# A change to a kernel

A Trainium2 kernel in raw Bass. Each change is traced through the code before it is run; then its result is given, and at the end why.

## The inputs

From the reference program:

~~~python
D_MODEL = 1024
BATCH = 1
SEQ = 1024
DEPTH = 1
DEC_BATCH = 8
DEC_SEQ = 1
PAST_LEN = 8192
PAGE_SIZE = 128
N_META = 16
RET_HEADS = 4
RET_HEAD_DIM = 128
RET_W = RET_HEADS * RET_HEAD_DIM
CONV_CH = D_MODEL - RET_W
CONV_WIDTH = 31
CHUNK = 128
ROPE_BASE = 10000.0
D_FF = ((8 * D_MODEL // 3 + 255) // 256) * 256
IN_COLS = 4 * RET_W + 2 * CONV_CH
EPS = 1e-6
kernel_name = "hymba_retnet_conformer_decode_step"
_drawn_inputs = setup_inputs
def setup_inputs(seed: int = 0) -> dict:
    key = jax.random.key(seed)
    ks = jax.random.split(key, 20)
    f32 = jnp.float32
    nrm = lambda k, shape, s: jax.random.normal(k, shape, f32) * s
    gain = lambda k: 1.0 + nrm(k, (DEPTH, D_MODEL), 0.05)
    return {
        "x_prompt": nrm(ks[0], (BATCH, SEQ, D_MODEL), 1.0),
        "x_sample": nrm(ks[1], (DEC_BATCH, DEC_SEQ, D_MODEL), 1.0),
        "state_ret": nrm(ks[2], (DEPTH, DEC_BATCH, RET_HEADS, RET_HEAD_DIM, RET_HEAD_DIM), 0.1),
        "state_conv": nrm(ks[3], (DEPTH, DEC_BATCH, CONV_WIDTH - 1, CONV_CH), 0.5),
        "meta_tokens": nrm(ks[4], (N_META, D_MODEL), 1.0),
        "norm_mix_pre": gain(ks[5]),
        "norm_mix_post": gain(ks[6]),
        "norm_ffn_pre": gain(ks[7]),
        "norm_ffn_post": gain(ks[8]),
        "w_in": nrm(ks[9], (DEPTH, D_MODEL, IN_COLS), D_MODEL ** -0.5),
        "conv_w": nrm(ks[10], (DEPTH, CONV_WIDTH, CONV_CH), CONV_WIDTH ** -0.5),
        "conv_b": nrm(ks[11], (DEPTH, CONV_CH), 0.02),
        "conv_ln_g": 1.0 + nrm(ks[12], (DEPTH, CONV_CH), 0.05),
        "conv_ln_b": nrm(ks[13], (DEPTH, CONV_CH), 0.02),
        "w_out": nrm(ks[14], (DEPTH, RET_W + CONV_CH, D_MODEL), (RET_W + CONV_CH) ** -0.5),
        "w_ffn_in": nrm(ks[15], (DEPTH, D_MODEL, 2 * D_FF), D_MODEL ** -0.5),
        "w_ffn_out": nrm(ks[16], (DEPTH, D_FF, D_MODEL), D_FF ** -0.5),
    }
def setup_inputs(seed=0):
    import zlib
    import numpy as np
    out = dict(_drawn_inputs(seed))
    spreads = {}
    factors = {'conv_ln_b': 4.899}
    for name, (base, spread) in spreads.items():
        noise = np.random.default_rng([zlib.crc32(name.encode()), seed]).standard_normal(out[name].shape)
        drawn = base * np.exp(spread * noise) if base else spread * noise
        out[name] = __import__('jax').numpy.asarray(drawn.astype(out[name].dtype))
    for name, factor in factors.items():
        out[name] = (out[name] * factor).astype(out[name].dtype)
    return out
~~~

## The kernel

This version passes the check below. Parts that the changes do not touch are left out, as marked.

~~~python
from contextlib import ExitStack
import concourse.bass as bass
from concourse import mybir
ALU = mybir.AluOpType
ACT = mybir.ActivationFunctionType
AX_X = mybir.AxisListType.X
F32 = mybir.dt.float32
F32R = mybir.dt.float32r
P = 128
D = 1024
SEQ = 1024
META = 16
NS = 8
H = 4
DH = 128
RW = H * DH
CC = D - RW
CT = CC // P
CW = 31
DFF = 2816
KT = D // P
EPS = 1e-6
PAST = 8192
ROPE_BASE = 10000.0
T_IN = META + SEQ + NS
T_OUT = SEQ + NS
TILES = SEQ // P
IN_CHUNKS = [(0, 350), (350, 350), (700, T_IN - 700)]
OC = T_OUT // 3
OUT_CHUNKS = [(i * OC, OC) for i in range(3)]
# ... lines 31 to 33 left out
SLOTS = 4
FRAW = 3
FSLOTS = 6
N_IN = 24
N_OUT = 8
# ... lines 39 to 45 stand in the diff
def gammas():
    return [1.0 - 2.0 ** (-5.0 - h) for h in range(H)]
def build(nc, x_prompt, x_sample, state_ret, state_conv, meta, n_mix_pre, n_mix_post, n_ffn_pre,
# ... lines 49 to 52 left out
    with ctx:
        def at(name, shape, off, dt=F32):
            return nc.alloc_sbuf_tensor_at(name, shape, dt, offset=off)
        def sem(name):
            return ctx.enter_context(nc.semaphore(name))
        A = (nc.sbuf_base + 31) // 32 * 32
        half_in, half_out = KT * T_IN * 4, KT * T_OUT * 4
        B = A + 2 * half_in
        C = B + 2 * half_in
# ... lines 62 to 65 left out
        mix_hi = at("mix_hi", [P, KT, T_OUT], A, F32R)
        mix_lo = at("mix_lo", [P, KT, T_OUT], A + half_out, F32R)
# ... lines 68 to 73 left out
        tile_b = T_IN * 4
        qT = at("qT", [P, H, T_IN], B)
        kT = at("kT", [P, H, T_IN], B + 4 * tile_b)
        vT = at("vT", [P, H, T_IN], B + 8 * tile_b)
        gT = at("gT", [P, H, T_IN], B + 12 * tile_b)
        rope = at("rope", [P, 2, T_IN], B + 12 * tile_b)
# ... lines 80 to 88 stand in the diff
        state_sb = at("state_sb", [P, H, NS, DH], C)
        w_hi = at("w_hi", [P, SLOTS, D], C + SLOTS * 4096, F32R)
        w_lo = at("w_lo", [P, SLOTS, D], C + SLOTS * 4096 + SLOTS * 4096, F32R)
# ... lines 92 to 118 left out
        ys = at("ys", [P, CT, NS], small + 1152)
        ysc = at("ysc", [P, CT, NS], small + 1280)
        st = at("st", [P, 160], small + 1408)
        nhalf = at("nhalf", [P, H], small + 2048)
        osT = at("osT", [P, H, NS], small + 2080)
        ost = at("ost", [H * NS, DH], small + 2208)
        h = [at(f"h{t}", [P, D], DD + 4096 * t if t < 5 else h_late + 4096 * (t - 5)) for t in range(9)]
        ident = t_sm[:, 0:P]
        last_u = R[0:CW - 1, 1].rearrange("p a n -> p (a n)")
        new_u = sqj[0:NS, :, :].rearrange("p a n -> p (a n)")
        ps = ctx.enter_context(nc.psum_tensor("ps", [P, 8, 512], F32))
        ps2 = ps[:, :, :].rearrange("p (a b) n -> p a (b n)", b=2)
# ... lines 131 to 137 left out
        s_whi, s_wlo = sem("w_hi_done"), sem("w_lo_done")
        s_job = sem("in_job_done")
# ... lines 140 to 146 left out
        s_vTt, s_S, s_vtok, s_ktok, s_st, s_O, s_kv, s_R, s_sq, s_red, s_ovar, s_orstd, s_on, s_oT, s_ret, s_rhi, s_rlo = (
            sem(n) for n in ("v_transposed", "scores_done", "v_tok_done", "k_tok_done", "scores_masked", "o_done",
                             "kv_done", "R_done", "o_squared", "o_sumsq", "o_var", "o_rstd", "o_normed",
                             "oT_done", "ret_out", "ret_hi", "ret_lo"))
        s_kcol, s_sgam, s_vb, s_vbd = (sem(n) for n in (
            "k_sample_scaled", "state_decayed", "v_sample_spread", "state_updated"))
        s_rp, s_cpout, s_csout = sem("ret_prompt_out"), sem("conv_prompt_out"), sem("conv_sample_out")
# ... lines 154 to 162 stand in the diff
        s_gains = sem("gains_in")
        s_h_in = [sem(f"h_in{t}") for t in range(9)]
        s_mT, s_mss, s_mvar, s_mr, s_mg, s_h, s_hss, s_hvar, s_hr, s_hs, s_hT, s_fhi, s_flo = (sem(n) for n in (
            "mix_transposed", "mix_sumsq", "mix_var", "mix_rstd", "mix_scaled", "h_done", "h_sumsq", "h_var",
            "h_rstd", "h_scaled", "h_transposed", "xf_hi_done", "xf_lo_done"))
        fraw_in = [sem(f"ffn_raw_in{r}") for r in range(FRAW)]
        f_whi, f_wlo = sem("ffn_w_hi"), sem("ffn_w_lo")
        s_gate, s_up, s_silu, s_prod, s_ahi, s_alo, s_down, s_acc, s_accz = (sem(n) for n in (
# ... lines 171 to 174 left out
        s_yout = sem("y_out")
        block = ctx.enter_context(nc.Block())
        CREDIT_AB = 6
        def in_bank(r, c):
            return (r % 2) * 3 + c
        def three_pass(out, hi, lo, mhi, mlo, first, last):
            nc.tensor.matmul(out, hi, mhi, start=first, stop=False)
# ... lines 182 to 188 stand in the diff
            return META + NS if t == 0 else P
        @block.sync
        def _(sp):
# ... lines 192 to 214 left out
            with sp.Fori(2, 6) as g:
                for r in range(SLOTS):
                    sp.wait_ge(s_wlo, SLOTS * g + r + 1)
                    sp.dma_start(raw[:, r, :].rearrange("p (k n) -> p k n", k=KT),
                                 w_in_v[:, :, bass.ds((g - 2) * RW + r * P, P)]).then_inc(raw_in[r], 16)
            sp.wait_ge(s_wlo, SLOTS + N_IN)
            for i in range(H):
                sp.dma_start(state_sb[:, i], state_ret[0, :, i].rearrange("b d e -> d b e")).then_inc(s_state[i], 16)
            sp.wait_ge(s_smc, 2)
            sp.dma_start(conv_prompt[0, 0], last_u).then_inc(s_cpout, 16)
# ... lines 225 to 241 stand in the diff
            sp.dma_start(gain_fp[:, :], n_ffn_pre[0:1, :].to_broadcast([P, D])).then_inc(s_gains, 16)
            for t in range(5):
                sp.dma_start(h[t][:, :], x_prompt[0, t * P:(t + 1) * P, :]).then_inc(s_h_in[t], 16)
            sp.wait_ge(s_wlo, SLOTS + N_IN + N_OUT)
            with sp.Fori(0, NG) as g:
                for r in range(FSLOTS):
                    sp.wait_ge(f_wlo, FSLOTS * g + r + 1)
                    if r < 4:
                        src = w_gu_v[:, :, bass.ds(g * (2 * P) + (r // 2) * P + (r % 2) * DFF, P)]
                        dst = f_raw[:, r % FRAW, :].rearrange("p (k n) -> p k n", k=KT)
                    else:
                        src = w_ffn_out[0, bass.ds(g * (2 * P) + (r - 4) * P, P), :]
                        dst = f_raw[:, r % FRAW, :]
                    sp.dma_start(dst, src).then_inc(fraw_in[r % FRAW], 16)
            sp.wait_ge(s_up, 6 * NG)
            sp.dma_start(g_last[:, :], n_ffn_post[0:1, :].to_broadcast([P, D])).then_inc(s_glast, 16)
            for t in range(9):
                c0, n = OUT_TILES[t]
                sp.wait_ge(s_y, t + 1)
# ... lines 261 to 267 stand in the diff
        def _(pool):
            g = nc.gpsimd
            def power(dst, src, wait, count, done):
                pool.wait_ge(wait, count)
                g.tensor_tensor(dst, src, nhalf[0:src.shape[0], 0:src.shape[1]], ALU.pow).then_inc(done, 1)
# ... lines 273 to 288 left out
            for j in range(24):
# ... lines 290 to 294 left out
                g.tensor_tensor(sw, sw, rope[:, 1, c0:c0 + n], ALU.mult).then_inc(s_sws, 1)
                pool.wait_ge(s_sws, j + 1)
                pool.wait_ge(s_t1, CREDIT_AB + j + 1)
                g.tensor_tensor(dst, rc[:, j % 2, 0:n], sw, ALU.add).then_inc(s_rot, 1)
                if j % 2:
                    pool_tap(18 + j // 2)
            pool_tap(CW - 1)
            def ln_power(n):
# ... lines 303 to 333 stand in the diff
            def h_power(t):
                n = OUT_TILES[t][1]
                power(st[0:n, 141 + t:142 + t], st[0:n, 132 + t:133 + t], s_hvar, t + 1, s_hr)
# ... lines 337 to 367 left out
        def _(act):
# ... lines 369 to 377 left out
            def x_square(t):
# ... lines 379 to 382 left out
                s.activation(junk0[0:n, :], x_st[0:n, t, :], ACT.Square,
                             accum_out=st[0:n, t:t + 1]).then_inc(s_ss, 1)
            def x_hi(t):
                act.wait_ge(s_xT, t + 1)
                src = ps2[:, t % 4, :].rearrange("p (k n) -> p k n", k=KT)
# ... lines 388 to 390 left out
                else:
                    c0 = META + (t - 1) * P
                    s.copy(xn_hi[:, :, c0:c0 + P], src).then_inc(s_xhi, 1)
            def w_split_hi(n):
                act.wait_ge(raw_in[n % SLOTS], 16 * (n // SLOTS + 1))
                m = n - SLOTS
                if 0 <= m < N_IN - SLOTS:
                    act.wait_ge(s_job, 3 * (m + 1))
# ... lines 399 to 405 stand in the diff
            for t in range(9):
                if t + 2 < 9:
# ... lines 408 to 410 left out
            s.copy(cw[:, :, :], ps[:, 2, 0:CT * (CW + 3)].rearrange("p (a n) -> p a n", a=CT)).then_inc(s_cw, 1)
            for n in range(LEADS):
                w_split_hi(n)
            def tap_product(k):
                w = CW - 1 - k
                win = u[:, 0, META + w:META + w + SEQ]
                if k == 0:
                    act.wait_ge(s_glu, 3)
                    s.activation(cacc[:, 1, :], win, ACT.Identity, bias=cw[:, 0, CW:CW + 1],
                                 scale=cw[:, 0, w:w + 1]).then_inc(s_pprod, 1)
# ... lines 421 to 426 left out
            for un in range(N_IN - SLOTS):
# ... lines 428 to 431 left out
                for c, (c0, n) in enumerate(IN_CHUNKS):
# ... lines 433 to 435 left out
                    src = ps[:, in_bank(un, c), 0:n]
# ... lines 437 to 467 left out
            s.copy(last_u, ps[0:CW - 1, 4, :]).then_inc(s_smc, 1)
            s.copy(new_u, ps[0:NS, 5, :]).then_inc(s_smc, 1)
            s.copy(v_s[:, :, :], ps[0:NS, 2, :].rearrange("p (a n) -> p a n", a=H)).then_inc(s_vs, 1)
            s.copy(ST[0:META, 0], ps[0:META, 0, :].rearrange("p (a n) -> p a n", a=H)).then_inc(s_vm, 1)
            def v_tok(n):
                c0 = META + n * P
# ... lines 474 to 482 stand in the diff
                act.wait_ge(s_nm, n + 1)
                if n >= 2:
# ... lines 485 to 488 left out
                s.activation(yn[0:m, n % 2, :], ps[0:m, y_bank(n), :], ACT.Identity,
                             bias=st[0:m, q + 2:q + 3], scale=st[0:m, q + 1:q + 2]).then_inc(s_yn, 1)
            def y_silu(n):
                m = P if n < TILES else NS
                c0 = META + n * P
                act.wait_ge(s_ynT, n + 1)
                for ct in range(CT):
                    dst = u[:, ct, c0:c0 + P] if n < TILES else ys[:, ct, :]
                    s.activation(dst, ps[:, 7, ct * P:ct * P + m], ACT.Silu,
                                 bias=cw[:, ct, CW + 2:CW + 3], scale=cw[:, ct, CW + 1:CW + 2]).then_inc(s_cs, 1)
            g_silu(1)
            v_tok(0)
            for n in range(TILES):
# ... lines 502 to 509 left out
                    act.wait_ge(s_csout, 32)
                if n >= 1:
# ... lines 512 to 557 stand in the diff
                act.dma_start(h[t][0:n, :], src).then_inc(s_h_in[t], 16)
            def mix_sum(t):
                n = OUT_TILES[t][1]
# ... lines 561 to 565 left out
                s.activation(sq3[0:n, :], ps2[0:n, t % 2, :], ACT.Square,
                             accum_out=st[0:n, 96 + t:97 + t]).then_inc(s_mss, 1)
            def h_sum(t):
# ... lines 569 to 575 left out
                s.activation(sq3[0:n, :], h[t][0:n, :], ACT.Square,
                             accum_out=st[0:n, 123 + t:124 + t]).then_inc(s_hss, 1)
# ... lines 578 to 585 stand in the diff
                    mix_sum(step)
                if 2 <= step < 9 + 2:
# ... lines 588 to 590 left out
            def ffn_hi(slot, raw_slot, count):
                act.wait_ge(fraw_in[raw_slot], count)
                dst = w_hi[:, slot, :] if slot < SLOTS else fx_hi[:, slot - SLOTS, :]
                s.copy(dst, f_raw[:, raw_slot, :]).then_inc(f_whi, 1)
# ... lines 595 to 601 stand in the diff
                    c0, n = OUT_CHUNKS[c]
# ... lines 603 to 606 left out
                    s.copy(act_hi[:, f, c0:c0 + n], prod[:, j % 2, :]).then_inc(s_ahi, 1)
# ... lines 608 to 614 left out
            for t in range(9):
                c0, n = OUT_TILES[t]
                act.wait_ge(s_fT, t + 1)
                s.activation(ps2[0:n, 2 + t % 2, :], ps2[0:n, t % 2, :], ACT.Square,
                             accum_out=st[0:n, 86 + 3 * (t % 2):87 + 3 * (t % 2)]).then_inc(s_fss, 1)
        @block.vector
        def _(dve):
# ... lines 622 to 652 left out
            def w_split_lo(n):
                dve.wait_ge(s_whi, n + 1)
                v.tensor_tensor(w_lo[:, n % SLOTS, :], raw[:, n % SLOTS, :],
                                w_hi[:, n % SLOTS, :].bitcast(F32), ALU.subtract).then_inc(s_wlo, 1)
# ... lines 657 to 755 left out
            def k_tok(n):
                c0 = META + n * P
                v.tensor_tensor(kT[:, :, c0:c0 + P], ps[:, 1, :].rearrange("p (a n) -> p a n", a=H),
                                t_sm[:, C_DECEND:C_DECEND + H].unsqueeze(2).to_broadcast([P, H, DH]),
                                ALU.mult).then_inc(s_ktok, 1)
            def ret_out(n):
                c0 = META + n * P
                dve.wait_ge(s_oT, n + 1)
                dve.wait_ge(s_vg, CREDIT_AB + 12 + (4 if c0 + P <= IN_CHUNKS[1][0] else 8 if c0 + P <= IN_CHUNKS[2][0] else 12))
# ... lines 765 to 771 stand in the diff
            def ln_stats(n):
                m = P if n < TILES else NS
                dve.wait_ge(s_yT, n + 1)
                v.bn_stats(st[0:m, 72:78], ps[0:m, y_bank(n), :]).then_inc(s_bn, 1)
                dve.wait_ge(s_bn, n + 1)
                v.bn_aggr(st[0:m, 78:80], st[0:m, 72:78]).then_inc(s_bna, 1)
# ... lines 778 to 781 left out
                v.tensor_scalar(st[0:m, q:q + 1], st[0:m, 79:80], 1.0, EPS, ALU.mult, ALU.add).then_inc(s_lvar, 1)
            def ln_shift(n):
                m = P if n < TILES else NS
                q = 80 + 3 * (n % 2)
# ... lines 786 to 797 stand in the diff
            k_tok(0)
            gam = gammas()
            for n in range(TILES):
                if n + 1 < TILES:
# ... lines 802 to 814 left out
                for hh in range(H):
                    ins = v.scalar_tensor_tensor(out=R[:, (n + 1) % 2, hh, :], in0=R[:, n % 2, hh, :],
                                                 scalar=gam[hh] ** P, in1=ps[:, 4, hh * DH:(hh + 1) * DH],
                                                 op0=ALU.mult, op1=ALU.add)
                ins.then_inc(s_R, 1)
                dve.wait_ge(s_orstd, n + 1)
                c0 = META + n * P
# ... lines 822 to 831 stand in the diff
                if n >= 1:
# ... lines 833 to 860 stand in the diff
                            ALU.subtract).then_inc(s_oslo, 1)
            def f_split_lo(slot, raw_slot, count):
                dve.wait_ge(f_whi, count)
                hi = w_hi[:, slot, :] if slot < SLOTS else fx_hi[:, slot - SLOTS, :]
                lo = w_lo[:, slot, :] if slot < SLOTS else fx_lo[:, slot - SLOTS, :]
                v.tensor_tensor(lo, f_raw[:, raw_slot, :], hi.bitcast(F32), ALU.subtract).then_inc(f_wlo, 1)
# ... lines 867 to 884 left out
            def h_var(t):
                n = OUT_TILES[t][1]
                dve.wait_ge(s_hss, t + 1)
                v.tensor_scalar(st[0:n, 132 + t:133 + t], st[0:n, 123 + t:124 + t], 1.0 / D, EPS,
                                ALU.mult, ALU.add).then_inc(s_hvar, 1)
            def h_scale(t):
# ... lines 891 to 894 left out
                v.scalar_tensor_tensor(out=h_sc[0:n, t % 3, :], in0=h[t][0:n, :],
                                       scalar=st[0:n, 141 + t:142 + t], in1=gain_fp[0:n, :],
# ... lines 897 to 906 stand in the diff
                if 3 <= step < 9 + 3:
# ... lines 908 to 952 left out
        def _(pe):
            mm = nc.tensor.matmul
            tr = pe.transpose
# ... lines 956 to 977 left out
            def unit(r, c, c0, n, mhi, mlo):
                out = ps[:, in_bank(r, c), 0:n]
                for k in range(KT):
# ... lines 981 to 996 stand in the diff
            project(4, 5, (s_t1, 24), s_vg, IN_CHUNKS, xn_hi, xn_lo, s_job)
            def g_job(j):
                r, (c0, n) = j % H, IN_CHUNKS[j // H]
                if j < H:
                    pe.wait_ge(s_wlo, SLOTS + N_IN - SLOTS + r + 1)
                if j >= 1:
                    pe.wait_ge(s_vg, CREDIT_AB + 12 + j)
# ... lines 1004 to 1064 left out
            def y_tok(n):
# ... lines 1066 to 1076 left out
                for ct in range(CT):
                    src = u[:, ct, META + n * P:META + (n + 1) * P] if n < TILES else ys[:, ct, :]
                    ins = tr(ps[0:m, y_bank(n), ct * P:(ct + 1) * P], src, ident)
                ins.then_inc(s_yT, 1)
            def y_back(n):
                m = P if n < TILES else NS
# ... lines 1083 to 1103 stand in the diff
            kv(ST[:, 1], ST[:, 0], META)
            load_chunk(0)
            for n in range(TILES):
                c = slice(META + n * P, META + (n + 1) * P)
                if n + 1 < TILES:
# ... lines 1109 to 1118 stand in the diff
                    v_spread(2 * n - 2)
                pe.wait_ge(s_st, n + 1)
                pe.wait_ge(s_vtok, n + 1)
                pe.wait_ge(s_R, n + 1)
# ... lines 1123 to 1129 stand in the diff
                    ins = mm(out, qT[:, hh, c], R[:, n % 2, hh, :], start=False, stop=True)
                ins.then_inc(s_O, 1)
# ... lines 1132 to 1139 stand in the diff
                    v_spread(2 * n - 1)
# ... lines 1141 to 1164 stand in the diff
                if t >= 2:
                    pe.wait_ge(s_mg, t - 1)
                for k in range(KT):
                    ins = tr(ps2[0:n, t % 2, k * P:(k + 1) * P], mixT[:, k, c0:c0 + n], ident)
                ins.then_inc(s_mT, 1)
            for step in range(9 + 3):
                if step < 9:
                    mix_back(step)
                t = step - 3
                if t >= 0:
# ... lines 1175 to 1186 stand in the diff
                    c0, n = OUT_CHUNKS[c]
                    pe.wait_ge(f_wlo, FSLOTS * i + FRAW + 2 * f + 2)
                    pe.wait_ge(s_prod, 6 * i + j + 1)
# ... lines 1190 to 1196 stand in the diff
                for j in range(24):
                    c, m = divmod(j, KT)
                    c0, n = OUT_CHUNKS[c]
# ... lines 1200 to 1218 left out
def tables():
# ... lines 1220 to 1223 left out
    scale = float(DH) ** -0.5
# ... lines 1225 to 1259 left out
~~~

## The check

Each version is built for the chip and then run in the instruction-level simulator with its race detector on. The run must end, and the outputs must be finite and agree with the reference within bounds. A version can fail by a data race, a semaphore race, a deadlock, NaN or inf, wrong values, a read of memory that it has not written, or a refusal by the build. The simulator fills memory that was never written with NaN and refuses most reads of bytes that still belong to an earlier tile.

## Change 1, to the kernel above

~~~diff
--- before.py
+++ after.py
@@ -39,7 +39,7 @@
 TAPS = (CT - 1) * CW
 OUT_TILES = [(i * P, P) for i in range(TILES)] + [(SEQ, NS)]
 LN_STEPS = [(0,), (1,), (2,), (3,), (4,), (5,), (6, 7), (8,)]
-RET_SPLITS = [(0, 4), (4, 6), (6, TILES)]
+PAIRS = [(0, 2), (2, 4), (4, 6), (6, TILES)]
 LEADS = 2
 C_DECEND, C_DECMETA, C_EPS = 128, 132, 136
 N_TAB = 140
@@ -80,9 +80,9 @@
         swp = at("swp", [P, 2, 350], B + 14 * tile_b)
         rc = at("rc", [P, 2, 350], B + 15 * tile_b)
         junk0 = at("junk0", [P, D], B + 15 * tile_b)
-        mixT = at("mixT", [P, KT, T_OUT], B)
-        xf_hi = at("xf_hi", [P, KT, T_OUT], B, F32R)
-        xf_lo = at("xf_lo", [P, KT, T_OUT], B + half_out, F32R)
+        mixT = at("mixT", [P, KT, T_OUT], B + 4 * tile_b)
+        xf_lo = at("xf_lo", [P, KT, T_OUT], B + 4 * tile_b, F32R)
+        xf_his = [at(f"xf_hi{i}", [P, KT // 2, T_OUT], B + i * (4 * tile_b + half_out), F32R) for i in range(2)]
         g_last = at("g_last", [P, D], B)
         o_last = at("o_last", [P, 9, D], B + 4096)
         raw = at("raw", [P, SLOTS, D], C)
@@ -154,9 +154,10 @@
         s_yT, s_bn, s_bna, s_lvar, s_lrstd, s_nm, s_yn, s_ynT, s_cs, s_chi, s_clo = (sem(n) for n in (
             "y_transposed", "bn_stats_done", "bn_aggr_done", "ln_var", "ln_rstd", "ln_shift", "y_normed",
             "yn_transposed", "conv_out", "conv_hi", "conv_lo"))
+        s_rsout = [sem(f"ret_sample_out{i}") for i in range(H)]
         s_state = [sem(f"state_in{i}") for i in range(H)]
-        s_rsout, s_os, s_osc, s_osT, s_ossq, s_osvar, s_osr, s_osn, s_osb, s_osg, s_oshi, s_oslo = (
-            sem(n) for n in ("ret_sample_out", "os_done", "os_copied",
+        s_os, s_osc, s_osT, s_ossq, s_osvar, s_osr, s_osn, s_osb, s_osg, s_oshi, s_oslo = (
+            sem(n) for n in ("os_done", "os_copied",
                              "os_transposed", "os_sumsq", "os_var", "os_rstd", "os_normed", "os_back", "os_gated",
                              "os_hi", "os_lo"))
         s_wojob, s_wo = sem("out_job_done"), sem("out_evacuated")
@@ -182,7 +183,7 @@
             nc.tensor.matmul(out, lo, mhi, start=False, stop=False)
             return nc.tensor.matmul(out, hi, mlo, start=False, stop=last)
         def o_bank(n):
-            return 3 + 2 * (n % 2)
+            return 3 + 2 * (n % 2) if n < 4 else 3
         def y_bank(t):
             return 7 if t < 5 else 6
         def rows_of(t):
@@ -225,17 +226,17 @@
             sp.dma_start(conv_sample[0, :, CW - 2, :], new_u).then_inc(s_csout, 16)
             sp.wait_ge(s_vbd, NS)
             for i in range(H):
-                sp.dma_start(ret_sample[0, :, i].rearrange("b d e -> d b e"), state_sb[:, i]).then_inc(s_rsout, 16)
-            sp.wait_ge(s_rsout, H * 16)
-            sp.wait_ge(s_os, 1)
+                sp.dma_start(ret_sample[0, :, i].rearrange("b d e -> d b e"), state_sb[:, i]).then_inc(s_rsout[i], 16)
             for r in range(SLOTS):
+                sp.wait_ge(s_rsout[r], 16)
+                sp.wait_ge(s_os, r + 1)
                 load_unit(r, w_out_v[:, :, r * P:(r + 1) * P], N_IN + r + 1)
             sp.wait_ge(s_R, TILES + 1)
             sp.dma_start(ret_prompt[0, 0].rearrange("h d e -> d h e"), R[:, TILES % 2]).then_inc(s_rp, 16)
             for r in range(SLOTS):
                 load_unit(r, w_out_v[:, :, (SLOTS + r) * P:(SLOTS + r + 1) * P], N_IN + SLOTS + r + 1)
-            sp.wait_ge(s_clo, TILES + 1)
-            sp.wait_ge(s_rlo, len(RET_SPLITS))
+            sp.wait_ge(s_clo, len(PAIRS) + 1)
+            sp.wait_ge(s_rlo, len(PAIRS))
             sp.wait_ge(s_oslo, 1)
             sp.wait_ge(s_rp, 16)
             sp.dma_start(gain_mp[:, :], n_mix_post[0:1, :].to_broadcast([P, D])).then_inc(s_gains, 16)
@@ -261,7 +262,8 @@
                 dst = y_prompt[0, c0:c0 + n, :] if t < TILES else y_sample[:, 0, :]
                 sp.dma_start(dst, o_last[0:n, t, :]).then_inc(s_yout, 16)
             sp.wait_ge(s_yout, 9 * 16)
-            sp.wait_ge(s_rsout, H * 16)
+            for i in range(H):
+                sp.wait_ge(s_rsout[i], 16)
             sp.wait_ge(s_cpout, 16)
             sp.wait_ge(s_csout, 32)
         @block.gpsimd
@@ -303,31 +305,25 @@
                 m = P if n < TILES else NS
                 q = 80 + 3 * (n % 2)
                 power(st[0:m, q + 1:q + 2], st[0:m, q:q + 1], s_lvar, n + 1, s_lrstd)
-            def conv_hi(n):
-                c0, m = OUT_TILES[n]
-                pool.wait_ge(s_cs, CT * (n + 1))
-                src = u[:, :, META + c0:META + c0 + P] if n < TILES else ys[:, :, :]
-                g.tensor_copy(mix_hi[:, H:KT, c0:c0 + m], src).then_inc(s_chi, 1)
+            def conv_lo(i):
+                pool.wait_ge(s_chi, i + 1)
+                c = slice(PAIRS[i][0] * P, PAIRS[i][1] * P) if i < len(PAIRS) else slice(SEQ, T_OUT)
+                src = u[:, :, META + c.start:META + c.stop] if i < len(PAIRS) else ys[:, :, :]
+                g.tensor_tensor(mix_lo[:, H:KT, c], src, mix_hi[:, H:KT, c].bitcast(F32),
+                                ALU.subtract).then_inc(s_clo, 1)
             gam = gammas()
             for hh in range(H):
                 pool.wait_ge(s_state[hh], 16)
                 g.tensor_scalar(state_sb[:, hh], state_sb[:, hh], gam[hh], None, ALU.mult).then_inc(s_sgam, 1)
-            conv_hi_steps = {5: (0, 1), 6: (2, 3, 4), 7: (5, 6)}
             for n in range(TILES):
                 power(st[:, 32:36], st[:, 28:32], s_ovar, n + 1, s_orstd)
-                if n == 7:
-                    power(st[0:H * NS, 61:62], st[0:H * NS, 60:61], s_osvar, 1, s_osr)
-                if n == 5:
-                    pool.wait_ge(s_job, 3 * N_IN)
-                for i, t in enumerate(LN_STEPS[n]):
+                for t in LN_STEPS[n]:
                     ln_power(t)
-                    if n == 6 and i == 0:
-                        conv_hi(2)
-                for t in conv_hi_steps.get(n, ()):
-                    if not (n == 6 and t == 2):
-                        conv_hi(t)
-            conv_hi(7)
-            conv_hi(8)
+                if n >= 5:
+                    conv_lo(n - 5)
+            conv_lo(3)
+            power(st[0:H * NS, 61:62], st[0:H * NS, 60:61], s_osvar, 1, s_osr)
+            conv_lo(4)
             def mix_power(t):
                 n = OUT_TILES[t][1]
                 power(st[0:n, 114 + t:115 + t], st[0:n, 105 + t:106 + t], s_mvar, t + 1, s_mr)
@@ -399,7 +395,7 @@
                 if N_IN - SLOTS <= m < N_IN:
                     act.wait_ge(s_job, 3 * N_IN - SLOTS + m - (N_IN - SLOTS) + 1)
                 elif m >= N_IN:
-                    act.wait_ge(s_wojob, 3 * (m - N_IN + 1))
+                    act.wait_ge(s_wojob, 2 * SLOTS + m - N_IN + 1)
                 s.copy(w_hi[:, n % SLOTS, :], raw[:, n % SLOTS, :]).then_inc(s_whi, 1)
             x_square(0)
             x_square(1)
@@ -474,9 +470,22 @@
                 act.wait_ge(s_vTt, n + 1)
                 s.copy(vT[:, :, c0:c0 + P], ps[:, 0, :].rearrange("p (a n) -> p a n", a=H)).then_inc(s_vtok, 1)
             def ret_hi(i):
-                a, b = RET_SPLITS[i]
+                a, b = PAIRS[i]
                 act.wait_ge(s_ret, b)
                 s.copy(mix_hi[:, 0:H, a * P:b * P], gT[:, :, META + a * P:META + b * P]).then_inc(s_rhi, 1)
+            def conv_hi(i):
+                c = slice(PAIRS[i][0] * P, PAIRS[i][1] * P) if i < len(PAIRS) else slice(SEQ, T_OUT)
+                if i == 0:
+                    act.wait_ge(s_job, 3 * N_IN)
+                act.wait_ge(s_cs, CT * (PAIRS[i][1] if i < len(PAIRS) else TILES + 1))
+                src = u[:, :, META + c.start:META + c.stop] if i < len(PAIRS) else ys[:, :, :]
+                s.copy(mix_hi[:, H:KT, c], src).then_inc(s_chi, 1)
+            def wo_evac(i):
+                c0, w = OUT_CHUNKS[i // SLOTS]
+                if i == 0:
+                    act.wait_ge(s_kv, TILES + 1)
+                act.wait_ge(s_wojob, i + 1)
+                s.copy(mixT[:, i % SLOTS, c0:c0 + w], ps[:, 2 * (i % 2), 0:w]).then_inc(s_wo, 1)
             def y_norm(n):
                 m = P if n < TILES else NS
                 q = 80 + 3 * (n % 2)
@@ -512,46 +521,56 @@
                     act.wait_ge(s_red, n)
                 s.activation(sqj[:, :, :], ps[:, o_bank(n), :].rearrange("p (a n) -> p a n", a=H),
                              ACT.Square).then_inc(s_sq, 1)
-                if n == 5:
-                    act.wait_ge(s_os, 1)
-                    s.copy(osT[:, :, :], ps[:, 7, 0:H * NS].rearrange("p (a n) -> p a n", a=H)).then_inc(s_osc, 1)
-                if n == 7:
-                    act.wait_ge(s_osT, 1)
-                    s.activation(ost[:, :], ps[0:H * NS, 0, 0:P], ACT.Square,
-                                 accum_out=st[0:H * NS, 59:60]).then_inc(s_ossq, 1)
                 y_norm(LN_STEPS[n][0])
                 if n < 5:
                     g_silu(2 * n + 3)
                 if n == 5:
+                    conv_hi(0)
                     ret_hi(0)
                 if n == 6:
+                    conv_hi(1)
                     y_silu(6)
                     y_norm(7)
+                    ret_hi(1)
                     w_split_hi(N_IN)
-                if n == 7:
-                    act.wait_ge(s_osr, 1)
-                    s.activation(ost[:, :], ps[0:H * NS, 0, 0:P], ACT.Copy,
-                                 scale=st[0:H * NS, 61:62]).then_inc(s_osn, 1)
-                    ret_hi(1)
-                    w_split_hi(N_IN + 1)
-                    y_silu(8)
+            conv_hi(2)
+            w_split_hi(N_IN + 1)
+            wo_evac(0)
+            y_silu(8)
             ret_hi(2)
             w_split_hi(N_IN + 2)
+            wo_evac(1)
+            act.wait_ge(s_os, H)
+            s.copy(osT[:, :, :], ps[:, 5, 0:H * NS].rearrange("p (a n) -> p a n", a=H)).then_inc(s_osc, 1)
             w_split_hi(N_IN + 3)
+            wo_evac(2)
+            conv_hi(3)
+            conv_hi(4)
+            act.wait_ge(s_osT, 1)
+            s.activation(ost[:, :], ps[0:H * NS, 5, P:2 * P], ACT.Square,
+                         accum_out=st[0:H * NS, 59:60]).then_inc(s_ossq, 1)
+            wo_evac(3)
+            ret_hi(3)
+            act.wait_ge(s_osr, 1)
+            s.activation(ost[:, :], ps[0:H * NS, 5, P:2 * P], ACT.Copy,
+                         scale=st[0:H * NS, 61:62]).then_inc(s_osn, 1)
+            wo_evac(4)
+            wo_evac(5)
             act.wait_ge(s_osg, 1)
             s.copy(mix_hi[:, 0:H, SEQ:T_OUT], osT[:, :, :]).then_inc(s_oshi, 1)
             def f_split_hi_first(r):
                 act.wait_ge(fraw_in[r % FRAW], 16 * (r // FRAW + 1))
                 act.wait_ge(s_wojob, 3 * (N_OUT - SLOTS + r + 1))
                 s.copy(w_hi[:, r, :], f_raw[:, r % FRAW, :]).then_inc(f_whi, 1)
-            for m in range(N_OUT):
+            for i in range(6, 3 * SLOTS):
+                wo_evac(i)
+                if i >= 2 * SLOTS:
+                    w_split_hi(N_IN + i - SLOTS)
+            for m in range(SLOTS, N_OUT):
                 for c, (c0, w) in enumerate(OUT_CHUNKS):
                     act.wait_ge(s_wojob, 3 * m + c + 1)
                     s.copy(mixT[:, m, c0:c0 + w], ps[:, in_bank(m, c), 0:w]).then_inc(s_wo, 1)
-                if m + SLOTS < N_OUT:
-                    w_split_hi(N_IN + SLOTS + m)
-                else:
-                    f_split_hi_first(m + SLOTS - N_OUT)
+                f_split_hi_first(m + SLOTS - N_OUT)
             for t in range(5, 9):
                 c0, n = OUT_TILES[t]
                 src = x_prompt[0, c0:c0 + n, :] if t < TILES else x_sample[:, 0, :]
@@ -578,8 +597,9 @@
             def xf_split_hi(t):
                 c0, n = OUT_TILES[t]
                 act.wait_ge(s_hT, t + 1)
-                s.copy(xf_hi[:, :, c0:c0 + n],
-                       ps2[:, 2 + t % 2, :].rearrange("p (k n) -> p k n", k=KT)[:, :, 0:n]).then_inc(s_fhi, 1)
+                src = ps2[:, 2 + t % 2, :].rearrange("p (k n) -> p k n", k=KT)
+                for i in range(2):
+                    s.copy(xf_his[i][:, :, c0:c0 + n], src[:, 4 * i:4 * i + 4, 0:n]).then_inc(s_fhi, 1)
             act.wait_ge(s_wlo, SLOTS + N_IN + N_OUT)
             for step in range(9 + 4):
                 if step < 9:
@@ -595,7 +615,7 @@
             def ffn_group(i, last):
                 for r in (4, 5):
                     act.wait_ge(s_down, 24 * i + 24)
-                    act.wait_ge(s_flo, 9)
+                    act.wait_ge(s_flo, 18)
                     ffn_hi(r, r % FRAW, 32 * i + 32)
                 for j in range(6):
                     f, c = divmod(j, 3)
@@ -765,7 +785,7 @@
                 gg = gT[:, :, c0:c0 + P]
                 v.tensor_tensor(gg, ps[:, 1, :].rearrange("p (a n) -> p a n", a=H), gg, ALU.mult).then_inc(s_ret, 1)
             def ret_lo(i):
-                a, b = RET_SPLITS[i]
+                a, b = PAIRS[i]
                 dve.wait_ge(s_rhi, i + 1)
                 v.tensor_tensor(mix_lo[:, 0:H, a * P:b * P], gT[:, :, META + a * P:META + b * P],
                                 mix_hi[:, 0:H, a * P:b * P].bitcast(F32), ALU.subtract).then_inc(s_rlo, 1)
@@ -786,12 +806,6 @@
                 dve.wait_ge(s_lrstd, n + 1)
                 v.tensor_scalar(st[0:m, q + 2:q + 3], st[0:m, 78:79], st[0:m, q + 1:q + 2], -1.0,
                                 ALU.mult, ALU.mult).then_inc(s_nm, 1)
-            def conv_lo(n):
-                dve.wait_ge(s_chi, n + 1)
-                c0, m = OUT_TILES[n]
-                src = u[:, :, META + c0:META + c0 + P] if n < TILES else ys[:, :, :]
-                v.tensor_tensor(mix_lo[:, H:KT, c0:c0 + m], src, mix_hi[:, H:KT, c0:c0 + m].bitcast(F32),
-                                ALU.subtract).then_inc(s_clo, 1)
             dve.wait_ge(s_kv, 1)
             v.tensor_copy(R[:, 0], ps[:, 4, :].rearrange("p (a n) -> p a n", a=H)).then_inc(s_R, 1)
             mask_scores(0)
@@ -822,10 +836,6 @@
                 v.tensor_tensor(qT[:, :, c0:c0 + P], ps[:, o_bank(n), :].rearrange("p (a n) -> p a n", a=H),
                                 st[:, 32:36].unsqueeze(2).to_broadcast([P, H, DH]), ALU.mult).then_inc(s_on, 1)
                 ln_stats(LN_STEPS[n][0])
-                if n == 7:
-                    dve.wait_ge(s_ossq, 1)
-                    v.tensor_scalar(st[0:H * NS, 60:61], st[0:H * NS, 59:60], 1.0 / DH, EPS,
-                                    ALU.mult, ALU.add).then_inc(s_osvar, 1)
                 ln_shift(LN_STEPS[n][0])
                 if 1 <= n < 5:
                     state_update(2 * n - 1)
@@ -833,28 +843,22 @@
                     ret_out(n - 1)
                 if n == 5:
                     ret_lo(0)
-                    conv_lo(0)
                 if n == 6:
                     ln_stats(7)
-                    conv_lo(1)
                     ln_shift(7)
-                    conv_lo(2)
+                    ret_lo(1)
                     w_split_lo(N_IN)
-                if n == 7:
-                    conv_lo(3)
-                    conv_lo(4)
-                    ret_lo(1)
-                    w_split_lo(N_IN + 1)
-            conv_lo(5)
-            ret_out(TILES - 1)
+            w_split_lo(N_IN + 1)
             ret_lo(2)
             w_split_lo(N_IN + 2)
-            conv_lo(6)
+            ret_out(TILES - 1)
             w_split_lo(N_IN + 3)
-            conv_lo(7)
-            conv_lo(8)
+            dve.wait_ge(s_ossq, 1)
+            v.tensor_scalar(st[0:H * NS, 60:61], st[0:H * NS, 59:60], 1.0 / DH, EPS,
+                            ALU.mult, ALU.add).then_inc(s_osvar, 1)
+            ret_lo(3)
             dve.wait_ge(s_osb, 1)
-            v.tensor_tensor(osT[:, :, :], ps[:, 0, 2 * P:2 * P + H * NS].rearrange("p (a n) -> p a n", a=H),
+            v.tensor_tensor(osT[:, :, :], ps[:, 5, 2 * P:2 * P + H * NS].rearrange("p (a n) -> p a n", a=H),
                             gT[:, :, META + SEQ:T_IN], ALU.mult).then_inc(s_osg, 1)
             dve.wait_ge(s_oshi, 1)
             v.tensor_tensor(mix_lo[:, 0:H, SEQ:T_OUT], osT[:, :, :], mix_hi[:, 0:H, SEQ:T_OUT].bitcast(F32),
@@ -897,10 +901,11 @@
                                        op0=ALU.mult, op1=ALU.mult).then_inc(s_hs, 1)
             def xf_split_lo(t):
                 c0, n = OUT_TILES[t]
-                dve.wait_ge(s_fhi, t + 1)
-                v.tensor_tensor(xf_lo[:, :, c0:c0 + n],
-                                ps2[:, 2 + t % 2, :].rearrange("p (k n) -> p k n", k=KT)[:, :, 0:n],
-                                xf_hi[:, :, c0:c0 + n].bitcast(F32), ALU.subtract).then_inc(s_flo, 1)
+                src = ps2[:, 2 + t % 2, :].rearrange("p (k n) -> p k n", k=KT)
+                for i in range(2):
+                    dve.wait_ge(s_fhi, 2 * t + 2)
+                    v.tensor_tensor(xf_lo[:, 4 * i:4 * i + 4, c0:c0 + n], src[:, 4 * i:4 * i + 4, 0:n],
+                                    xf_his[i][:, :, c0:c0 + n].bitcast(F32), ALU.subtract).then_inc(s_flo, 1)
             for step in range(9 + 4):
                 if 1 <= step < 9 + 1:
                     mix_scale(step - 1)
@@ -981,16 +986,14 @@
                     ins = three_pass(out, w_hi[:, r, k * P:(k + 1) * P], w_lo[:, r, k * P:(k + 1) * P],
                                      mhi[:, k, c0:c0 + n], mlo[:, k, c0:c0 + n], k == 0, k == KT - 1)
                 return ins
-            def project(g0, g1, before, credit, chunks, mhi, mlo, done, ready=None):
+            def project(g0, g1, before, credit, chunks, mhi, mlo, done, credit0=0):
                 with pe.Fori(g0, g1) as g:
                     for r in range(SLOTS):
                         pe.wait_ge(s_wlo, SLOTS * g + SLOTS + r + 1)
                         for c, (c0, n) in enumerate(chunks):
-                            if r == 0 and ready is not None:
-                                ready(c)
                             if r < 2 and before is not None:
                                 pe.wait_ge(before[0], before[1] + 3 * r + c + 1)
-                            pe.wait_ge(credit, 3 * (SLOTS * (g - g0) + r) + c + 1)
+                            pe.wait_ge(credit, 3 * (SLOTS * (g - g0) + r) + c + 1 + credit0)
                             unit(r, c, c0, n, mhi, mlo).then_inc(done, 1)
             project(0, 2, None, s_ab, IN_CHUNKS, xn_hi, xn_lo, s_job)
             project(2, 4, (s_ab, 24), s_t1, IN_CHUNKS, xn_hi, xn_lo, s_job)
@@ -1083,21 +1086,41 @@
                 pe.wait_ge(s_yn, n + 1)
                 if 1 <= n < 5:
                     pe.wait_ge(s_vbd, 2 * n)
-                elif n == 5:
-                    pe.wait_ge(s_osc, 1)
-                elif n > 5:
+                elif n >= 5:
                     pe.wait_ge(s_cs, CT * n)
                 for ct in range(CT):
                     ins = tr(ps[:, 7, ct * P:ct * P + m], yn[0:m, n % 2, ct * P:(ct + 1) * P], ident[0:m, 0:m])
                 ins.then_inc(s_ynT, 1)
-            def sample_o():
-                pe.wait_ge(s_vbd, NS)
-                pe.wait_ge(s_cs, CT * 5)
-                for hh in range(H):
-                    for b in range(NS):
-                        ins = mm(ps[:, 7, hh * NS + b:hh * NS + b + 1], state_sb[:, hh, b, :],
-                                 qT[:, hh, META + SEQ + b:META + SEQ + b + 1], start=True, stop=True)
+            def sample_o(hh):
+                if hh == 0:
+                    pe.wait_ge(s_vbd, NS)
+                    pe.wait_ge(s_on, 4)
+                for b in range(NS):
+                    ins = mm(ps[:, 5, hh * NS + b:hh * NS + b + 1], state_sb[:, hh, b, :],
+                             qT[:, hh, META + SEQ + b:META + SEQ + b + 1], start=True, stop=True)
                 ins.then_inc(s_os, 1)
+            def out_job(i):
+                c, r = divmod(i, SLOTS)
+                c0, n = OUT_CHUNKS[c]
+                if c == 0:
+                    pe.wait_ge(s_wlo, SLOTS + N_IN + r + 1)
+                if i == 0:
+                    pe.wait_ge(s_vtok, TILES)
+                elif i == 1:
+                    pe.wait_ge(s_st, TILES)
+                else:
+                    pe.wait_ge(s_wo, CREDIT_AB + i - 1)
+                if r == 0:
+                    last = (2, 3, 4)[c]
+                    pe.wait_ge(s_clo, last + (c == 2))
+                    pe.wait_ge(s_rlo, last)
+                    if c == 2:
+                        pe.wait_ge(s_oslo, 1)
+                for k in range(KT):
+                    ins = three_pass(ps[:, 2 * (i % 2), 0:n], w_hi[:, r, k * P:(k + 1) * P],
+                                     w_lo[:, r, k * P:(k + 1) * P], mix_hi[:, k, c0:c0 + n],
+                                     mix_lo[:, k, c0:c0 + n], k == 0, k == KT - 1)
+                ins.then_inc(s_wojob, 1)
             pe.wait_ge(s_km, 1)
             pe.wait_ge(s_vm, 1)
             pe.wait_ge(s_smc, 2)
@@ -1109,10 +1132,10 @@
                     load_chunk(n + 1)
                 if n >= 1:
                     y_back(LN_STEPS[n][0] - 1)
+                if n == 6:
+                    sample_o(2)
                 if n == 7:
-                    pe.wait_ge(s_osc, 1)
-                    pe.wait_ge(s_vtok, TILES)
-                    tr(ps[0:H * NS, 0, 0:P], osT[:, :, :].rearrange("p a n -> p (a n)"), ident).then_inc(s_osT, 1)
+                    out_job(0)
                 if n < 5:
                     g_job(2 * n + 2)
                 if 1 <= n < 5:
@@ -1123,7 +1146,7 @@
                 if n == 0:
                     pe.wait_ge(s_smc, 2)
                 if n >= 2:
-                    pe.wait_ge(s_on, n - 1)
+                    pe.wait_ge(s_on, n - 1 if n < 5 else n)
                 for hh in range(H):
                     out = ps[:, o_bank(n), hh * DH:(hh + 1) * DH]
                     mm(out, ST[:, n % 2, hh, :], vT[:, hh, c], start=True, stop=False)
@@ -1132,8 +1155,10 @@
                 pe.wait_ge(s_ktok, n + 1)
                 kv(kT[:, :, c], vT[:, :, c], P)
                 if n == 5:
-                    sample_o()
+                    sample_o(0)
                 y_tok(LN_STEPS[n][0])
+                if n == 5:
+                    sample_o(1)
                 if n < 5:
                     g_job(2 * n + 3)
                 if 1 <= n < 5:
@@ -1141,24 +1166,23 @@
                 if n >= 1:
                     o_back(n - 1)
                 if n == 6:
+                    sample_o(3)
                     y_back(6)
                     y_tok(7)
+            out_job(1)
             y_back(8)
+            out_job(2)
             o_back(TILES - 1)
+            pe.wait_ge(s_osc, 1)
+            tr(ps[0:H * NS, 5, P:2 * P], osT[:, :, :].rearrange("p a n -> p (a n)"), ident).then_inc(s_osT, 1)
+            out_job(3)
+            out_job(4)
             pe.wait_ge(s_osn, 1)
-            tr(ps[:, 0, 2 * P:2 * P + H * NS], ost[:, :], ident[0:H * NS, 0:H * NS]).then_inc(s_osb, 1)
-            def mix_ready(c):
-                last = -(-(OUT_CHUNKS[c][0] + OUT_CHUNKS[c][1]) // P)
-                pe.wait_ge(s_clo, last)
-                pe.wait_ge(s_rlo, sum(a < min(last, TILES) for a, _ in RET_SPLITS))
-                if c == 0:
-                    pe.wait_ge(s_R, TILES + 1)
-                    pe.wait_ge(s_osg, 1)
-                if c == 1:
-                    pe.wait_ge(s_ret, TILES)
-                if c == 2:
-                    pe.wait_ge(s_oslo, 1)
-            project(6, 8, None, s_wo, OUT_CHUNKS, mix_hi, mix_lo, s_wojob, mix_ready)
+            tr(ps[:, 5, 2 * P:2 * P + H * NS], ost[:, :], ident[0:H * NS, 0:H * NS]).then_inc(s_osb, 1)
+            for i in range(5, 3 * SLOTS):
+                out_job(i)
+            pe.wait_ge(s_wo, CREDIT_AB + 3 * SLOTS)
+            project(7, 8, None, s_wo, OUT_CHUNKS, mix_hi, mix_lo, s_wojob, 3 * SLOTS)
             pe.wait_ge(s_wo, CREDIT_AB + 3 * N_OUT)
             def mix_back(t):
                 c0, n = OUT_TILES[t]
@@ -1175,12 +1199,12 @@
                     c0, n = OUT_TILES[t]
                     pe.wait_ge(s_hs, t + 1)
                     if t >= 2:
-                        pe.wait_ge(s_flo, t - 1)
+                        pe.wait_ge(s_flo, 2 * (t - 1))
                     for k in range(KT):
                         ins = tr(ps2[:, 2 + t % 2, k * P:k * P + n], h_sc[0:n, t % 3, k * P:(k + 1) * P],
                                  ident[0:n, 0:n])
                     ins.then_inc(s_hT, 1)
-            pe.wait_ge(s_flo, 9)
+            pe.wait_ge(s_flo, 18)
             def ffn_group(i):
                 for j in range(6):
                     f, c = divmod(j, 3)
@@ -1190,7 +1214,7 @@
                     for bank, slot, done in ((j % 2, 2 * f, s_gate), (2 + j % 2, 2 * f + 1, s_up)):
                         for k in range(KT):
                             ins = three_pass(ps[:, bank, 0:n], w_hi[:, slot, k * P:(k + 1) * P],
-                                             w_lo[:, slot, k * P:(k + 1) * P], xf_hi[:, k, c0:c0 + n],
+                                             w_lo[:, slot, k * P:(k + 1) * P], xf_his[k // 4][:, k % 4, c0:c0 + n],
                                              xf_lo[:, k, c0:c0 + n], k == 0, k == KT - 1)
                         ins.then_inc(done, 1)
                 pe.wait_ge(f_wlo, FSLOTS * i + FRAW + FSLOTS)
~~~

### Trace

1. Hunks in order.
- `PAIRS` replaces `RET_SPLITS`: four column pairs of 256.
- `mixT`, `xf_lo` move to `B + 4 * tile_b`; `xf_his` is two halves.
- `s_rsout` becomes four semaphores; `o_bank` is 3,5,3,5,3,3,3,3.
- SP: `raw` reloads gated per slot on `s_rsout[r]` and `s_os`; new counts for `s_clo`, `s_rlo`.
- Pool: `conv_lo` replaces `conv_hi`; the `s_osvar` power moves to the tail.
- ACT: `conv_hi`, `wo_evac`, tail reordered; sample output in bank 5; `s_wojob` thresholds.
- DVE: `conv_lo` removed, tail reordered, `xf_split_lo` in two halves.
- PE: `sample_o(hh)`, `out_job(i)` in banks 0 and 2, tail, `project(7, 8, ...)`, `s_flo` doubled.

2. Addresses. `tile_b` = 4192, `half_out` = 33024. Region B has 16 × 4192 = 67072 bytes. `mixT` covers 16768 to 49792, inside kT and vT (16768 to 50304), clear of qT and gT. `xf_his[0]` covers 0 to 16512 and `xf_his[1]` covers 49792 to 66304. They do not overlap `xf_lo` and they fit. All offsets are multiples of 32. Lines 92 to 118 are left out, so a tenant of B's last kilobyte cannot be seen.

3. Does `xf_lo` destroy `mixT` too early? Both have the same shape and offset, so tile t's columns coincide. `xf_split_lo(t)` waits `s_fhi >= 2t + 2`, which follows `s_hT >= t + 1`; PE issues those transposes after `mix_back(t)`, and matmuls complete in order. Closed. The xf halves cover dead qT, the end of vT and gT: the last gT reader precedes `s_osg`, which leads through `s_oslo` to out_job(8).

4. Early `mixT` writes. `wo_evac(0..11)` write m = 0..3, ending 16512 bytes in, so only kT (16768) is hit. `act.wait_ge(s_kv, TILES + 1)` is meta plus eight `kv` calls, and kv(7) is the last kT reader. m = 4 reaches vT later, also after kv(7). `o_back` reads qT, which is not touched.

5. o(4) uses bank 3 and waits `s_on >= 3`, so o(2) is consumed. For n = 5, 6, 7 the wait is `s_on >= n`, so o(n-1) is consumed. ACT's square precedes `s_on` through red, var and rstd. Can o(6) deadlock? `s_on` 6 needs only DVE step 5 up to its normalisation, which needs ACT square(5) and Pool power(5); Pool has reached it, because step 4 has no `conv_lo`. For o(7), Pool step 5 runs conv_lo(0), fed by ACT `conv_hi(0)` in step 5: `s_cs` 8 and `s_job` 72 are met, the last `g_job(11)` being at n = 4. Closed.

6. Bank 5 for samples. `sample_o(0)` waits `s_vbd` NS and `s_on` 4, so o(3) has left. ACT copies columns 0:32 after `s_os >= 4`; PE transposes into P:2P after `s_osc`; ACT reads that for Square and Copy; PE writes 2P onward after `s_osn`; DVE reads after `s_osb`. Each engine change has a wait, so the whole-bank collision rule of the Trainium skill's PSUM page is met. Clearing of bits affects no accumulation, since each sample matmul stands alone.

7. State reuse. `state_sb[:, hh]` is 8 × 128 × 4 = 4096 bytes, exactly `raw` slot hh. SP waits `s_rsout[r]` 16 and `s_os >= r + 1` before slot r. Increments come at steps 5, 5, 6, 6. One DMA per semaphore makes 16 unambiguous, as the Trainium skill's DMA page requires.

8. Pairs against chunks. OC = 344. Chunk 0 ends at 344, within pair 2's end 512; chunk 1 ends at 688, within 768; chunk 2 needs all four plus samples. `out_job` waits `s_clo` 2, 3, 5 and `s_rlo` 2, 3, 4, plus `s_oslo`. Pool does conv_lo(0) to (4), DVE ret_lo(0) to (3). Counts agree with SP's waits of 5 and 4.

9. Out-job banks. Job 0 takes bank 0 after `s_vtok` 8; job 1 takes bank 2 after `s_st` 8. That scores sit in bank 2 is in left-out lines. Job i >= 2 waits `s_wo >= 6 + i - 1`, meaning evacuation i-2 is done, the same bank. `project(7, 8)` first waits 18, all twelve evacuated. Its job x waits x + 13, so x = 6 needs 19, the evacuation of x = 0 with the same `in_bank`. Bank 4's last reader, the R update, and bank 1's `ret_out(7)` precede ret_lo(3) on DVE, and `s_rlo` 4 was met by job 8. The Trainium skill states that DVE's queue is strict FIFO.

10. Weight slots. Job i reads slot i % 4; its last use is i = 8 + r. `w_split_hi(28 + r)` has m = 24 + r and waits `2 * SLOTS + r + 1` = 9 + r. `s_wlo` for `project(7, 8)` is 33 + r, which w_split_lo(28 + r) yields from the initial 4. `f_split_hi_first(r)` waits 3(5 + r), matching 12 + 3(r + 1).

11. Tail deadlock, middle. PE step 7 out_job(0) needs w_split_lo(24), `s_clo` 2 and `s_rlo` 2, all due in step 6. Step 6: y_back(6) needs y_norm(6) and y_silu(5); y_tok(7) then feeds ln_stats(7), Pool `ln_power(7)`, ln_shift(7), y_norm(7). ACT `conv_hi(1)` needs `s_cs` 16 only. `ret_hi(1)` needs `s_ret` 4. No cycle.

12. Tail deadlock, end. out_job(1) needs w_split 25, before y_silu(8) on ACT; y_back(8) then lets y_silu(8) go. out_job(2) needs w_split 26, after `ret_hi(2)` (`s_ret` 6, met). `o_back(7)` follows, freeing DVE `ret_out(7)` and w_split_lo(27). ACT's osT copy precedes w_split_hi(27), so PE's `s_osc` is met. out_job(3) gets slot 3. Square gives `s_ossq`; DVE, past w_split_lo(27), gives `s_osvar`; Pool, past conv_lo(3), gives `s_osr`. out_job(4) needs evacuation 2, which precedes conv_hi(3). `s_osn` then frees the transpose, out_job(5) to (7), DVE `s_osg`, ACT `s_oshi`, DVE `s_oslo`, and out_job(8). Pool's conv_lo(4) gets chi 5 earlier. No cycle.

13. New operands. Pool `conv_lo` reads `u` or `ys` and `mix_hi`, all SBUF, so the PSUM ban is respected. It waits `s_chi`, which ACT raises after waiting `s_cs`, so `ys` is written first (36 for conv_hi(4)). The overlay of xn by mix is guarded once, by `s_job` 72 in `conv_hi(0)`, ahead of `ret_hi(0)` on ACT; `conv_lo` and `ret_lo` follow through `s_chi` and `s_rhi`.

14. Split xf counts. ACT raises `s_fhi` twice per tile; DVE waits 2t + 2 and raises `s_flo` twice. PE waits 2(t - 1) before reusing ps2 pair 2 + t % 2, then 18. `xf_his[k // 4][:, k % 4]` matches `src[:, 4 * i:4 * i + 4]`. Left-out lines may hold further waits on these; none printed is stale.

15. Weighing. The riskiest new access is `wo_evac` writing `mixT` over kT while retention ends; `act.wait_ge(s_kv, TILES + 1)` closes it. Next is the interleaved tail, whose chain step 12 walks to its end. No printed line gives a failure, so the forecast is a pass, with residual risk in the left-out lines.

Verdict before the run: it passes the check (chance of passing: 85 in 100).

### Result

The version passed the check.

## Why change 1 passed

A near version failed with a data race:

~~~text
RaceCondition: Single-core race (core 0)
READ(qT_58) without proper synchronization with prior op WRITE(mixT_66) which is Activation instruction #257, but this READ is only synchronized with Activation instructions through #256.
Prior Instruction I-1315 : ACT TensorCopy wait:S[out_job_done]>=2 out=[dt.float32@mixT_66_set+1032:[[8256, 128], [1, 344]]] in=[dt.float32@ps_set+1024:[[4096, 128], [1, 344]]]  update:S[out_evacuated]++1
[cut]
~~~

From that version to this one (the hunks that bear on the fault; 5 others are left out):

~~~diff
--- before.py
+++ after.py
@@ -81,7 +81,7 @@
         rc = at("rc", [P, 2, 350], B + 15 * tile_b)
         junk0 = at("junk0", [P, D], B + 15 * tile_b)
-        mixT = at("mixT", [P, KT, T_OUT], B)
-        xf_hi = at("xf_hi", [P, KT, T_OUT], B, F32R)
-        xf_lo = at("xf_lo", [P, KT, T_OUT], B + half_out, F32R)
+        mixT = at("mixT", [P, KT, T_OUT], B + 4 * tile_b)
+        xf_lo = at("xf_lo", [P, KT, T_OUT], B + 4 * tile_b, F32R)
+        xf_his = [at(f"xf_hi{i}", [P, KT // 2, T_OUT], B + i * (4 * tile_b + half_out), F32R) for i in range(2)]
         g_last = at("g_last", [P, D], B)
         o_last = at("o_last", [P, 9, D], B + 4096)
@@ -483,4 +483,6 @@
             def wo_evac(i):
                 c0, w = OUT_CHUNKS[i // SLOTS]
+                if i == 0:
+                    act.wait_ge(s_kv, TILES + 1)
                 act.wait_ge(s_wojob, i + 1)
                 s.copy(mixT[:, i % SLOTS, c0:c0 + w], ps[:, 2 * (i % 2), 0:w]).then_inc(s_wo, 1)
~~~

The weakest place is `wo_evac`, which lets ACT write `mixT` while retention work is still reading region B. In the near version `mixT` starts at `B`, the same offset as `qT`. Its second evacuation (wait `out_job_done` >= 2, written at column offset 1032 = one `T_OUT` row) lands on the last 16 columns of `qT` head 0 and the first 328 of head 1, and a later read of `qT`, likely the transposes of `o_back(TILES - 1)`, which PE issues after `out_job(2)`, is ordered only through ACT instruction #256, one short of that write.

Here `mixT` starts at `B + 4 * tile_b` = B + 16768, the end of `qT`. The first twelve evacuations fill m = 0 to 3, 16512 bytes, so they touch only `kT`. `act.wait_ge(s_kv, TILES + 1)` holds the first one until `kv(7)`, the last printed read of `kT`, has completed; later ACT writes follow that wait.

The move makes the old contiguous `xf_hi` impossible beside `xf_lo`, hence `xf_his` at B and B + 49792, with `s_fhi` and `s_flo` counted twice per tile. The deciding rule, that an overlaying write needs a semaphore order with the old tenant's reads on another engine, is shown by the message; the offsets come from the code.

The trace in hindsight. Steps 2 and 4 decided it: offsets put `mixT` clear of `qT`, and `s_kv` guards `kT`. Step 9's scores in bank 2, step 2's end of region B and the bodies of `kv` and `o_back` rested on left-out lines; the pass settles those for the simulator. Step 12's deadlock walk is settled likewise. Chip behaviour: not run.

To carry over. When a buffer's first write is moved earlier into a phase that still reads overlaid tiles, compute the byte range of each early write and find, for every tile beneath it, the wait that covers that tile's last read.
